# A change to a kernel

A Trainium2 kernel in raw Bass. Each change is traced through the code before it is run; then its result is given, and at the end why.

## The inputs

From the reference program:

~~~python
D_MODEL = 1024
BATCH = 1
SEQ = 1024
DEPTH = 1
DEC_BATCH = 8
DEC_SEQ = 4
PAST_LEN = 1024
PAGE_SIZE = 128
HEAD_DIM = 64
MIX_W = D_MODEL
N_HEADS = MIX_W // HEAD_DIM
H_FOX = N_HEADS // 2
H_NSA = N_HEADS - H_FOX
NSA_KV = 2
NSA_GH = H_NSA // NSA_KV
FOX_W = H_FOX * HEAD_DIM
NSA_W = H_NSA * HEAD_DIM
KV_W = NSA_KV * HEAD_DIM
CMP_LEN = 32
CMP_STRIDE = 16
CMP_HID = 4 * HEAD_DIM
SEL_LEN = 64
N_SELECT = 16
WINDOW = 512
Q_BLOCK = 128
N_BUCKETS = 32
MAX_DISTANCE = 128
D_FF = ((8 * D_MODEL // 3 + 127) // 128) * 128
CONV_W = 3
FORGET_BIAS = 4.0
IN_COLS = 3 * FOX_W + H_FOX + NSA_W + 6 * KV_W + 3 * H_NSA
EPS = 1e-6
NEG = -1e30
TINY = 1e-30
FORCE_SCORE = 1e4
SCALE = HEAD_DIM ** -0.5
kernel_name = 'hymba_fox_nsa_convffn_step'
_drawn_inputs = setup_inputs
def setup_inputs(seed: int = 0) -> dict:
    key = jax.random.key(seed)
    ks = jax.random.split(key, 24)
    n_pages = PAST_LEN // PAGE_SIZE
    n_used = DEC_BATCH * n_pages
    n_pool = n_used + max(1, n_used // 4)
    w_buf = min(WINDOW, PAST_LEN)
    def nrm(k, shape, s=1.0):
        return s * jax.random.normal(k, shape, jnp.float32)
    page_table = jax.random.permutation(ks[0], n_pool)[:n_used].reshape(DEC_BATCH, n_pages).astype(jnp.int32)
    return {
        'x_prompt': nrm(ks[1], (BATCH, SEQ, D_MODEL)),
        'x_sample': nrm(ks[2], (DEC_BATCH, DEC_SEQ, D_MODEL)),
        'cache_fox_kv': nrm(ks[3], (DEPTH, n_pool, PAGE_SIZE, 2, H_FOX, HEAD_DIM)),
        'cache_fox_logf': jax.nn.log_sigmoid(FORGET_BIAS + nrm(ks[4], (DEPTH, n_pool, PAGE_SIZE, H_FOX))),
        'cache_nsa_kv': nrm(ks[5], (DEPTH, n_pool, PAGE_SIZE, 4, NSA_KV, HEAD_DIM)),
        'state_win_kv': nrm(ks[6], (DEPTH, DEC_BATCH, w_buf, 2, NSA_KV, HEAD_DIM)),
        'state_conv': nrm(ks[7], (DEPTH, DEC_BATCH, CONV_W - 1, D_FF)),
        'page_table': page_table,
        'norm1_g': 1.0 + nrm(ks[8], (DEPTH, D_MODEL), 0.05),
        'w_in': nrm(ks[9], (DEPTH, D_MODEL, IN_COLS), D_MODEL ** -0.5),
        'b_forget': FORGET_BIAS + nrm(ks[10], (DEPTH, H_FOX), 0.1),
        'cmp_pos': nrm(ks[11], (DEPTH, 2, CMP_LEN, HEAD_DIM), 0.1),
        'cmp_w1': nrm(ks[12], (DEPTH, 2, CMP_LEN * HEAD_DIM, CMP_HID), (CMP_LEN * HEAD_DIM) ** -0.5),
        'cmp_b1': nrm(ks[13], (DEPTH, 2, CMP_HID), 0.01),
        'cmp_w2': nrm(ks[14], (DEPTH, 2, CMP_HID, HEAD_DIM), CMP_HID ** -0.5),
        'out_norm_g': 1.0 + nrm(ks[15], (DEPTH, MIX_W), 0.05),
        'w_out': nrm(ks[16], (DEPTH, MIX_W, D_MODEL), MIX_W ** -0.5),
        'norm2_g': 1.0 + nrm(ks[17], (DEPTH, D_MODEL), 0.05),
        'w_gu': nrm(ks[18], (DEPTH, D_MODEL, 2 * D_FF), D_MODEL ** -0.5),
        'conv_w': nrm(ks[19], (DEPTH, CONV_W, D_FF), CONV_W ** -0.5),
        'conv_b': nrm(ks[20], (DEPTH, D_FF), 0.01),
        'w_down': nrm(ks[21], (DEPTH, D_FF, D_MODEL), D_FF ** -0.5),
        'rel_bias': nrm(ks[22], (N_BUCKETS, H_NSA), 0.3),
        'final_norm_g': 1.0 + nrm(ks[23], (D_MODEL,), 0.05),
    }
def setup_inputs(seed=0):
    import zlib
    import numpy as np
    out = dict(_drawn_inputs(seed))
    spreads = {}
    factors = {'cmp_b1': 6.128, 'conv_b': 8.0}
    for name, (base, spread) in spreads.items():
        noise = np.random.default_rng([zlib.crc32(name.encode()), seed]).standard_normal(out[name].shape)
        drawn = base * np.exp(spread * noise) if base else spread * noise
        out[name] = jnp.asarray(drawn.astype(out[name].dtype))
    for name, factor in factors.items():
        out[name] = (out[name] * factor).astype(out[name].dtype)
    return out
~~~

## The kernel

This version passes the check below. Parts that the changes do not touch are left out, as marked.

~~~python
import math
from contextlib import ExitStack
import numpy as np
import concourse.bass as bass
from concourse import mybir
F32 = mybir.dt.float32
BF16 = mybir.dt.bfloat16
FR = mybir.dt.float32r
I32 = mybir.dt.int32
ALU = mybir.AluOpType
ACT = mybir.ActivationFunctionType
AX = mybir.AxisListType.X
ds = bass.ds
P = 128
D = 1024
T = 1024
NB, NQ = 8, 4
NS = NB * NQ
TT = T + NS
NT = T // P
KD = D // P
# ... lines 22 to 33 left out
NF = FF // P
# ... lines 35 to 37 left out
ROWS = [P] * NT + [NS]
CH = TT // 3
# ... lines 40 to 45 left out
        self.eng, self.sem, self.done, self.at = eng, sem, 0, 0
# ... lines 47 to 60 left out
class Phase:
# ... lines 62 to 66 left out
    def __exit__(self, *a):
        done = self.stack.__exit__(*a)
# ... lines 69 to 72 left out
    def sb(self, name, shape, dt=F32):
        return self.stack.enter_context(self.nc.sbuf_tensor(name, shape, dt))
    def far(self, name, shape, dt=F32):
        return self.stack.enter_context(self.nc.sbuf_tensor(name, shape, dt, side="right"))
    def ps(self, name, shape, dt=F32):
        return self.stack.enter_context(self.nc.psum_tensor(name, shape, dt))
# ... lines 79 to 85 left out
def split_products(pe, out, a, b, at, bt, start, stop):
    pe.matmul(out, a[0][at], b[0][bt], start=start, stop=False)
    pe.matmul(out, a[0][at], b[1][bt], start=False, stop=False)
    return pe.matmul(out, a[1][at], b[0][bt], start=False, stop=stop)
def settled(eng, c):
    eng.sem_inc(c.passed, 1)
def front(c):
# ... lines 93 to 111 left out
    with Phase(nc) as ph:
# ... lines 113 to 151 left out
        s_v = ph.sem("table_copies")
# ... lines 153 to 172 left out
        s_lo = ph.sem("cmp_rows_split")
# ... lines 174 to 178 left out
        s_g = ph.sem("cmp_gelu")
# ... lines 180 to 185 left out
        def load_rows(eng, which, q, part):
# ... lines 187 to 191 left out
            for i in range(4):
                p = 4 * part + i
                side = slice((p % 2) * 64, (p % 2) * 64 + 64)
# ... lines 195 to 203 left out
        def _(sp):
# ... lines 205 to 229 left out
            sp.wait_ge(s_v, 6)
# ... lines 231 to 279 left out
        def _(pe):
            def turn(t):
# ... lines 282 to 287 left out
                if n >= 2:
                    pe.wait_ge(s_lo, n - 1)
# ... lines 290 to 295 left out
            def products(m):
                b, k, a = steps[m]
                S = seqs(b)
                between = list(during[m])
                if m == 0:
                    pe.wait_ge(s_pad, 6)
                if a == 0:
                    pe.wait_ge(s_lo, last_of(b, k))
                if m >= 2:
                    pe.wait_ge(s_g, m - 1)
                for j in range(16):
                    if b == 0 and a == 0 and j == 0:
                        pe.wait_ge(s_wd, 2 * k + 1)
                    if b == 0 and a == 0 and j == 8:
                        pe.wait_ge(s_wd, 2 * k + 2)
                    cols = np.s_[:, 0:S, :, j % 8, j // 8:j // 8 + 64]
                    x = [t[cols].rearrange("p s g n -> p (s g) n") for t in xt[k]]
                    dst = hid[m % 2][:, 0:S * G * 64].rearrange("p (x n) -> p x n", n=64)
                    wt = [t[:, k, j, a * P:(a + 1) * P] for t in w1]
                    pe.matmul(dst, wt[0], x[0], start=(j == 0), stop=False)
                    pe.matmul(dst, wt[0], x[1], start=False, stop=False)
                    ins = pe.matmul(dst, wt[1], x[0], start=False, stop=(j == 15))
                    if j % 4 == 1 and between:
                        turn(between.pop(0))
                ins.then_inc(s_hid, 1)
                for t in between:
                    turn(t)
# ... lines 323 to 339 left out
            def outputs(b):
                S = seqs(b)
                pe.wait_ge(s_g, 4 * b + 4)
                if b == 0:
                    pe.wait_ge(s_small, 32)
                    pe.wait_ge(s_v, 8)
# ... lines 346 to 361 left out
            def tables():
                pe.wait_ge(s_ld, 16 * 4)
                pe.matmul(ps_r[0:NBK + 1, :], rel[:, :], rb[:, :], start=True, stop=True).then_inc(s_pe, 1)
                pe.wait_ge(s_v, 1)
                pe.matmul(ps_row[0:H, 0:383], rba[:, :], oh[:, :], start=True, stop=True).then_inc(s_pe, 1)
            def wide_tables():
                pe.wait_ge(s_tl, 32)
                pe.wait_ge(s_v, 5)
# ... lines 370 to 377 left out
            def gathered():
                pe.wait_ge(s_lf, 16)
                pe.wait_ge(s_oh, 2)
                pe.wait_ge(s_v, 6)
# ... lines 382 to 412 left out
        def _(act):
            def round_w1(n):
                k, half = n // 2, n % 2
                act.wait_ge(s_raw[n % 2], 16 * (n // 2 + 1))
                act.activation(w1[0][:, k, 8 * half:8 * half + 8, :], raw[n % 2][:, :, :], ACT.Copy).then_inc(s_wh, 1)
            def round_rows(t):
# ... lines 419 to 423 left out
                act.activation(kept(xt[k][0], s, half), turned(n), ACT.Copy).then_inc(s_hi, 1)
            def gelu(m):
# ... lines 426 to 432 left out
                act.activation(hs[:, 2 * k + a, 0:n], hid[m % 2][:, 0:n], ACT.Gelu_apprx_tanh, bias=c.b1[:, 2 * k + a:2 * k + a + 1]).then_inc(s_g, 1)
# ... lines 434 to 444 left out
            act.activation(pos_s[:, :, :, 0], ps_s[:, 0:32].rearrange("p (k j) -> p k j", k=2), ACT.Copy).then_inc(s_ph, 1)
# ... lines 446 to 459 left out
        def _(dve):
# ... lines 461 to 465 left out
            def rest_rows(t):
# ... lines 467 to 469 left out
                dve.tensor_tensor(kept(xt[k][1], s, half), turned(n), kept(xt[k][0], s, half), ALU.subtract).then_inc(s_lo, 1)
# ... lines 471 to 498 left out
            dve.tensor_scalar(rba[:, :], ps_r[0:NBK + 1, :], one_last[:, 0:1], None, ALU.add).then_inc(s_v, 1)
            dve.wait_ge(s_v, 1)
            for q in range(NQ):
                dve.tensor_copy(rbx[:, q, :, :, q], rba[:, :].rearrange("p (s h) -> p s h", s=1).to_broadcast([NBK + 1, QB, H])).then_inc(s_v, 1)
# ... lines 503 to 505 left out
            dve.tensor_copy(ro[:, :], ps_row[0:H, 0:383]).then_inc(s_v, 1)
            dve.wait_ge(s_pe, 3)
            dve.tensor_copy(c.bias_s[:, :], ps_s[:, 0:451]).then_inc(s_v, 1)
            dve.wait_ge(s_pe, 4)
            dve.tensor_copy(c.cb[:, :, 47:63], ps_c[:, :, :].rearrange("p m h -> p h m")).then_inc(s_v, 1)
# ... lines 511 to 577 left out
def project(c):
# ... lines 579 to 582 left out
    NR = len(ROWS)
# ... lines 584 to 619 left out
    with Phase(nc) as ph:
        ph.far("w_rows_split1_place", [P, 2, KD, 512])
        c.at_kr = nc.sbuf_base
        ws = [split(ph, "w_rows_split0", [P, KD, 512]), c.ws1]
# ... lines 624 to 633 left out
        acc = [ph.ps(f"z_acc{i}", [P, 512]) for i in range(2)]
        tp = [ph.ps(f"z_tp{i}", [P, 4, P]) for i in range(2)]
# ... lines 636 to 640 left out
        s_lo = ph.sem("w_rows_split")
# ... lines 642 to 666 left out
        def _(sp):
# ... lines 668 to 673 left out
            for ci, (kind, col, n) in enumerate(chunks):
                if ci < 2:
                    continue
                sp.wait_ge(s_lo, PIECES * (ci - 1))
# ... lines 678 to 682 left out
            for k in range(2):
                sp.wait_ge(s_lo, PIECES * (5 + k))
# ... lines 685 to 705 left out
        def _(pe):
# ... lines 707 to 726 left out
            def product(s):
# ... lines 728 to 732 left out
                for k in range(KD):
                    if t == 0 and k % KP == 0:
                        pe.wait_ge(s_lo, PIECES * ci + k // KP + 1)
# ... lines 736 to 760 left out
        def _(act):
            def copy(t):
                act.wait_ge(s_nt, t + 1)
                act.activation(c.hT[0][:, :, t * P:t * P + ROWS[t]], ntp[t % 2][:, :, 0:ROWS[t]], ACT.Copy).then_inc(s_nh, 1)
            def rounded(ci, pieces):
# ... lines 766 to 768 left out
                for k in pieces:
                    at = np.s_[:, k * KP:(k + 1) * KP, 0:width(ci)]
                    act.activation(ws[ci % 2][0][at], w[ci % 2][at], ACT.Copy).then_inc(s_hi, 1)
            def evacuated(s):
# ... lines 773 to 786 left out
                if rowwise[s]:
                    rows = ROWS[t]
                    act.activation(z[s % 3][0:rows, 0:width(ci)], acc[s % 2][0:rows, 0:width(ci)], ACT.Copy).then_inc(s_z, 1)
# ... lines 790 to 824 left out
        def _(dve):
# ... lines 826 to 829 left out
            def rest(t):
                dve.wait_ge(s_nh, t + 1)
                at = np.s_[:, :, t * P:t * P + ROWS[t]]
                dve.tensor_tensor(c.hT[1][at], ntp[t % 2][:, :, 0:ROWS[t]], c.hT[0][at], ALU.subtract).then_inc(s_nl, 1)
            def rests(ci, pieces):
                for k in pieces:
                    at = np.s_[:, k * KP:(k + 1) * KP, 0:width(ci)]
                    dve.wait_ge(s_hi, PIECES * ci + k + 1)
                    dve.tensor_tensor(ws[ci % 2][1][at], w[ci % 2][at], ws[ci % 2][0][at], ALU.subtract).then_inc(s_lo, 1)
# ... lines 839 to 846 left out
            def key_copies(n):
# ... lines 848 to 860 left out
                else:
                    dst = {"k_fox": c.kf_new[:, :, :], "nsa": c.ks_new[:, :, :], "win": c.kw_new[:, :, :]}[kind]
                    dve.tensor_copy(dst, tp[n % 2][:, 0:nb, 0:rows]).then_inc(s_kt, 1)
# ... lines 864 to 871 left out
            for s, (ci, t) in enumerate(steps):
# ... lines 873 to 902 left out
                if s == FIRST_Q + 9:
# ... lines 904 to 906 left out
                    dve.tensor_copy(c.lf_new[:, :], lp[2][0:H, 0, 0:NS]).then_inc(s_lf, 1)
# ... lines 908 to 919 left out
        def _(pool):
# ... lines 921 to 941 left out
            for s, (ci, t) in enumerate(steps):
# ... lines 943 to 956 left out
                if s == FIRST_Q + 9:
                    pool.wait_ge(s_lf, 2)
                    pool.dma_start(d["logf_p"][0, 0].rearrange("(t p) h -> p t h", p=P), fl[:, 0:NT, 3, :]).then_inc(s_fo, 16)
                    pool.dma_start(d["logf_s"][0].rearrange("b q h -> (b q) h"), fl[0:NS, NT, 3, :]).then_inc(s_fo, 16)
# ... lines 961 to 1002 left out
def sample_attention(c):
# ... lines 1004 to 1008 left out
    with Phase(nc) as ph:
# ... lines 1010 to 1056 left out
        s_gc = ph.sem("gates_copied")
# ... lines 1058 to 1174 left out
        def _(pe):
            def free(n):
                if n >= 2:
                    pe.wait_ge(s_ev[n % 2], copied_before(n % 2, n))
            def copied(tag):
                n = number[tag]
                for bank in range(2):
                    pe.wait_ge(s_ev[bank], copied_before(bank, n + 1))
# ... lines 1183 to 1221 left out
            def fox_scores(B, k):
# ... lines 1223 to 1233 left out
                if k == 3:
                    new = slice(T, T + NQ)
# ... lines 1236 to 1362 left out
            pe.wait_ge(s_gc, 1)
# ... lines 1364 to 1415 left out
        def _(act):
            def copy(tags):
                for tag in tags:
                    n = number[tag]
                    if n % 2 == 1:
                        act.wait_ge(s_tr, n + 1)
                        act.activation(target(tag), tr[1][:, :].rearrange("p (j n) -> p j n", j=4), ACT.Copy).then_inc(s_ev[1], 1)
# ... lines 1423 to 1453 left out
        def _(dve):
# ... lines 1455 to 1565 left out
            ins.then_inc(s_gc, 1)
            dve.wait_ge(s_gc, 1)
# ... lines 1568 to 1657 left out
def compressed_attention(c, pa):
    nc, d = c.nc, c.d
    with Phase(nc) as ph:
# ... lines 1661 to 1728 left out
        def _(act):
            for x in range(NT + 1):
                if 0 <= x - 1 < NT:
# ... lines 1732 to 1735 left out
                    act.activation(pT[t % 2][:, :, :], T_[t % 2][:, :, :], ACT.Copy).then_inc(s_c, 1)
# ... lines 1737 to 1775 left out
def prompt_attention(c, pa):
# ... lines 1777 to 1808 left out
    freed_by = {n: before for bank in of_bank for before, n in zip(bank, bank[1:])}
    bank_of = {n: i for i, bank in enumerate(of_bank) for n in bank}
    with Phase(nc) as ph:
        q, k, v = pa.q, pa.k, pa.v
        oj = [ph.sb(f"pa_job_out{i}", [P, NT, HD]) for i in range(2)]
        width, bias, s_fb, s_nb = pa.width, pa.bias, pa.s_fb, pa.s_nb
        sc = [ph.sb(f"pa_scores{i}", [P, T]) for i in range(3)]
        pT = [split(ph, f"pa_probs_T{i}", [P, NT + 1, 2, P]) for i in range(2)]
        oT = [ph.sb(f"pa_out_T{i}", [P, 2 * P]) for i in range(2)]
        nm = ph.sb("pa_neg_max", [P, NK])
        sm = ph.sb("pa_sums", [P, NK])
# ... lines 1820 to 1826 stand in the diff
        s_s = ph.sem("pa_scored")
        s_m = ph.sem("pa_biased")
        s_e = ph.sem("pa_exps")
        s_t = ph.sem("pa_turned")
        s_ca = ph.sem("pa_copied_act")
        s_cd = ph.sem("pa_copied_dve")
        s_o = ph.sem("pa_values")
# ... lines 1834 to 1841 left out
        def bank(n):
            return S[chunks[n][0] % 2][:, 512:1024] if spare(n) else PT[bank_of[n]]
# ... lines 1844 to 2025 left out
        def _(act):
            for s in range(NU + 6):
# ... lines 2028 to 2033 left out
                if s >= 6 and s % 2 == 0 and (s - 6) // 2 < NPR:
# ... lines 2035 to 2037 left out
                    act.activation(oT[p % 2][:, :], O[p % 2][:, 0:2 * P], ACT.Copy).then_inc(s_ev, 1)
                if 0 <= s - 2 < NU:
# ... lines 2040 to 2042 left out
                    for n in of_unit[e]:
# ... lines 2044 to 2046 left out
                        act.activation(pT[p % 2][0][:, slot:slot + m, e % 2, :], bank(n)[:, 0:m * P].rearrange("p (m n) -> p m n", n=P),
                                       ACT.Copy).then_inc(s_ca, 1)
            act.activation(rt[:, 0:1], c.one[:, :], ACT.Sqrt)
        @block.vector
        def _(dve):
# ... lines 2052 to 2101 left out
            for s in range(NU + 8):
# ... lines 2103 to 2106 left out
                if 0 <= s - 2 < NU:
                    e = s - 2
                    for n in of_unit[e]:
# ... lines 2110 to 2113 left out
                        dve.tensor_tensor(lo, bank(n)[:, 0:m * P].rearrange("p (m n) -> p m n", n=P), hi, ALU.subtract).then_inc(s_cd, 1)
def output_and_norm(c, oT, wo, gate):
    nc, d = c.nc, c.d
    W = D // 2
    NR = len(ROWS)
    with Phase(nc) as ph:
        raw, x, g1, g2 = c.op_raw, c.op_x, c.op_g1, c.op_g2
        assert nc.sbuf_base == c.at_op
        ph.sb("op_x_place", [P, 3, D])
        xn = ph.sb("op_xn", [P, D])
        ph.sb("op_gains_place", [P, 2, D])
        x_s = ph.sb("op_o_s", [P, D])
        sq1 = ph.sb("op_sq1", [P, D])
        sq2 = ph.sb("op_sq2", [P, D])
# ... lines 2128 to 2134 stand in the diff
        s_wp = ph.sem("w_out_rest_pool")
        s_wd = ph.sem("w_out_rest_dve")
        s_xs = ph.sem("o_s_loaded")
        s_st = [ph.sem(f"op_stored{i}") for i in range(3)]
        s_ss1, s_ms1, s_rt1, s_rr1, s_xn1 = (ph.sem(f"o_{n}") for n in ("squares", "mean", "root", "inverse", "normed"))
        s_t1, s_c1, s_l1 = (ph.sem(f"o_{n}") for n in ("turned", "copied", "rest_kept"))
        s_ss2, s_ms2, s_rt2, s_rr2, s_xn2 = (ph.sem(f"x1_{n}") for n in ("squares", "mean", "root", "inverse", "normed"))
        s_t2, s_c2, s_l2 = (ph.sem(f"x1_{n}") for n in ("turned", "copied", "rest_kept"))
        s_pe = ph.sem("op_products")
        s_v = ph.sem("op_added")
        block = ph.block()
        def o_rows(t, a, b):
            return c.o[:, t, a:b] if t < NT else x_s[0:NS, a:b]
        def turned(tp, t):
            return tp[:, :].rearrange("p (k n) -> p k n", k=KD)[:, :, 0:ROWS[t]]
        def tile(w_, t):
            return oT[w_][:, :, t * P:t * P + ROWS[t]]
        @block.sync
        def _(sp):
            for k in range(4, KD):
# ... lines 2155 to 2157 left out
            sp.dma_start(x_s[0:NS, :], d["os_d"]).then_inc(s_xs, 16)
# ... lines 2159 to 2166 left out
            gate.load(sp, 0)
        @block.tensor
        def _(pe):
            def turn_o(t):
                rows = ROWS[t]
                pe.wait_ge(s_xn1, t + 1)
                if t:
                    pe.wait_ge(s_l1, t)
                for k in range(KD):
                    ins = pe.transpose(tp1[:, k * P:k * P + rows], o_rows(t, k * P, (k + 1) * P), c.ident[0:rows, 0:rows])
                ins.then_inc(s_t1, 1)
            def product(t):
                rows = ROWS[t]
                pe.wait_ge(s_l1, t + 1)
                if t >= 2:
                    pe.wait_ge(s_v, t - 1)
                for k in range(KD):
# ... lines 2184 to 2187 left out
                    for a in range(2):
                        ins = split_products(pe, acc[t % 2][0:rows, a * 512:(a + 1) * 512], oT, wo, np.s_[:, k, t * P:t * P + rows],
                                             np.s_[:, k, a * 512:(a + 1) * 512], k == 0, k == KD - 1)
                ins.then_inc(s_pe, 1)
            def turn_x(t):
                rows = ROWS[t]
                pe.wait_ge(s_xn2, t + 1)
                if t:
                    pe.wait_ge(s_l2, t)
# ... lines 2197 to 2202 stand in the diff
                if 1 <= step <= NR:
# ... lines 2204 to 2209 stand in the diff
                rows = ROWS[t]
                if t == NT:
                    act.wait_ge(s_xs, 16)
                if t:
                    act.wait_ge(s_ss1, 2 * t)
                for k in range(2):
# ... lines 2216 to 2220 left out
            def copy_o(t):
                act.wait_ge(s_t1, t + 1)
                act.activation(tile(0, t), turned(tp1, t), ACT.Copy).then_inc(s_c1, 1)
            def squares_x(t):
                rows = ROWS[t]
                act.wait_ge(s_v, t + 1)
# ... lines 2227 to 2232 left out
            def copy_x(t):
                act.wait_ge(s_t2, t + 1)
                act.activation(tile(0, t), turned(tp2, t), ACT.Copy).then_inc(s_c2, 1)
            def round_w(k):
                act.wait_ge(s_w[k], 16)
                act.activation(wo[0][:, k, :], raw[:, k, :], ACT.Copy).then_inc(s_wh, 1)
# ... lines 2239 to 2243 left out
            for k in range(1, KD):
                round_w(k)
            for step in range(1, NR + 3):
                if step < NR:
                    copy_o(step)
                if 0 <= step - 3 < NR:
                    copy_x(step - 3)
                if 0 <= step - 2 < NR:
                    squares_x(step - 2)
                    root_x(step - 2)
                if step + 1 < NR:
                    squares_o(step + 1)
                    root_o(step + 1)
                if step == NR:
                    gate.round(act, 0)
        @block.vector
        def _(dve):
# ... lines 2261 to 2274 left out
            def rest_o(t):
                dve.wait_ge(s_c1, t + 1)
                dve.tensor_tensor(tile(1, t), turned(tp1, t), tile(0, t), ALU.subtract).then_inc(s_l1, 1)
            def add(t):
# ... lines 2279 to 2281 left out
                dve.tensor_tensor(x[t % 3][0:rows, :], acc[t % 2][0:rows, :], x[t % 3][0:rows, :], ALU.add).then_inc(s_v, 1)
# ... lines 2283 to 2295 left out
            def rest_x(t):
                dve.wait_ge(s_c2, t + 1)
                dve.tensor_tensor(tile(1, t), turned(tp2, t), tile(0, t), ALU.subtract).then_inc(s_l2, 1)
# ... lines 2299 to 2316 left out
        def _(pool):
# ... lines 2318 to 2320 left out
            for t, rows in enumerate(ROWS):
                pool.wait_ge(s_v, t + 1)
# ... lines 2323 to 2327 left out
class GateWeights:
    def __init__(self, c, late, at):
        nc = c.nc
        self.d = c.d["w_gu"][0].rearrange("(k p) n -> p k n", p=P)
        self.w, self.ws = [], []
        for n in ("gate", "up"):
            self.w.append(nc.alloc_sbuf_tensor_at(f"w_{n}", [P, KD, P], F32, offset=at))
            self.ws.append(tuple(nc.alloc_sbuf_tensor_at(f"w_{n}_split_{x}", [P, KD, P], FR, offset=at + (i + 1) * 4 * D)
# ... lines 2336 to 2338 left out
        self.s_w = [late.sem(f"w_{n}_loaded") for n in ("gate", "up")]
        self.s_hi = [late.sem(f"w_{n}_rounded") for n in ("gate", "up")]
        self.s_lo = [late.sem(f"w_{n}_split") for n in ("gate", "up")]
    def load(self, sp, f):
        for side in range(2):
            sp.dma_start(self.w[side][:, :, :], self.d[:, :, ds(f * P + side * FF, P)]).then_inc(self.s_w[side], 16)
    def round(self, act, f):
        for side in range(2):
            act.wait_ge(self.s_w[side], 16 * f + 16)
            act.activation(self.ws[side][0][:, :, :], self.w[side][:, :, :], ACT.Copy).then_inc(self.s_hi[side], 1)
    def rest(self, pool, f):
        for side in range(2):
            pool.wait_ge(self.s_hi[side], f + 1)
            pool.tensor_tensor(self.ws[side][1][:, :, :], self.w[side][:, :, :], self.ws[side][0][:, :, :], ALU.subtract)\
                .then_inc(self.s_lo[side], 1)
class DownAhead:
    def __init__(self, nc, at, s_first):
        HW, HT = D // 2, T // 2
        def place(name, shape, dt=F32):
            nonlocal at
            at, here = at + 4 * math.prod(shape[1:]), at
# ... lines 2360 to 2367 left out
def gate_up(c, hT, act_T, gate, ahead):
    nc, d = c.nc, c.d
    SG = NQ + 2
    with Phase(nc) as ph:
        w, ws, s_w, s_hi, s_lo = gate.w, gate.ws, gate.s_w, gate.s_hi, gate.s_lo
        at = gate.end
        def table(name, shape):
            nonlocal at
            at, here = at + 4 * math.prod(shape[1:]), at
            return nc.alloc_sbuf_tensor_at(name, shape, F32, offset=here)
        GW = 2 + T + NB * SG
# ... lines 2379 to 2382 left out
        NE = (NF + 3) // 4
        LAST = NF - 1
        up_raw = gate.w[1][:, :, :].rearrange("p k n -> p (k n)")
        edge_rows = [t[0:2 + 2 * NB, at:at + 512] for t in (g[0], gc[0], up_raw) for at in (0, 512)]
        cw_rows = table("conv_w_rows", [P, P])
        cw = table("conv_w_T", [P, 4, NF])
# ... lines 2389 to 2395 stand in the diff
        s_et = ph.sem("hist_turned")
        s_ec = ph.sem("hist_copied")
        s_g = ph.sem("gate_products")
        s_u = ph.sem("up_products")
        s_gc = ph.sem("gate_copied")
        s_z = ph.sem("halo_zeroed")
        s_cv = ph.sem("convolved")
        s_si = ph.sem("silu_done")
        s_a = ph.sem("act_done")
# ... lines 2405 to 2414 left out
        def _(sp):
# ... lines 2416 to 2418 left out
            with sp.Fori(1, NF) as f:
                for side in range(2):
                    sp.wait_ge(s_lo[side], f)
                    sp.dma_start(w[side][:, :, :], gate.d[:, :, ds(f * P + side * FF, P)]).then_inc(s_w[side], 16)
            sp.dma_start(ahead.first[:, :, :], d["w_down"][0, 0:2 * P, 0:D // 2].rearrange("(f p) n -> p f n", p=P)).then_inc(ahead.s_first, 16)
            for n in range(NE):
                at = np.s_[n * 512:min(n * 512 + 512, FF)]
# ... lines 2426 to 2431 left out
        def _(pe):
            def tables():
                pe.wait_ge(s_ld, 48)
                pe.transpose(E_[0][:, 0, 0:4 * NF], cw_rows[0:4 * NF, :], c.ident[0:4 * NF, 0:4 * NF]).then_inc(s_et, 1)
                for f in range(NF):
                    if f % 4 == 0:
                        pe.wait_ge(s_ec, f // 4 if f else 1)
                    ins = pe.transpose(E_[(f // 4 + 1) % 2][:, f % 4, 0:2 * NB], rows_io[0:2 * NB, f * P:(f + 1) * P],
# ... lines 2440 to 2462 stand in the diff
                if n == NE - 1:
                    pe.wait_ge(s_ed, 1)
# ... lines 2465 to 2473 stand in the diff
                for k in range(KD):
                    ins = split_products(pe, U_[:, n, 0:CH], ws[1], hT, np.s_[:, k, :],
                                         np.s_[:, k, n * CH:(n + 1) * CH], k == 0, k == KD - 1)
                    if k == KD - 1:
                        ins.then_inc(s_ul, 1)
                    if n == 0 and k in (3, KD - 1):
# ... lines 2480 to 2485 left out
        def _(act):
            act.sem_inc(s_gc, 1)
            act.sem_inc(s_g, 1)
            act.sem_inc(s_u, 1)
            act.wait_ge(s_z, 2)
            act.wait_ge(s_ec, NE + 1)
            def rounded(f):
                for side, used in enumerate((s_g, s_u)):
                    act.wait_ge(s_w[side], 16 * f + 16)
                    act.wait_ge(used, f + 1)
                    act.activation(ws[side][0][:, :, :], w[side][:, :, :], ACT.Copy).then_inc(s_hi[side], 1)
            def gate_columns(f, b):
# ... lines 2498 to 2506 stand in the diff
            def columns(f, b):
                gate_columns(f, b)
                silu(f, b)
            columns(0, 0)
            rounded(1)
            columns(1, 1)
# ... lines 2513 to 2516 left out
            rounded(LAST - 1)
            columns(LAST - 1, 0)
            rounded(LAST)
            gate_columns(LAST, 1)
            act.wait_ge(s_a, LAST + 1)
            act.wait_ge(s_lo[1], LAST + 1)
            for n in range(NE):
                m = min(4, NF - 4 * n)
                act.wait_ge(s_xt, n + 1)
                act.activation(edge_rows[n][:, 0:m * P], E_[n % 2][0:2 + 2 * NB, 0:m, :].rearrange("p a n -> p (a n)"), ACT.Copy).then_inc(s_xc, 1)
            silu(LAST, 1)
            act.wait_ge(ahead.s_first, 16)
            act.activation(ahead.ws0[0][:, :], ahead.first[:, 0, :], ACT.Copy).then_inc(s_ph, 1)
            act.wait_ge(s_pa, 1)
            act.activation(ahead.a_s0[0][:, :], ahead.a_sum[0][:, :], ACT.Copy).then_inc(s_ph, 1)
        @block.vector
        def _(dve):
# ... lines 2534 to 2544 left out
            dve.sem_inc(s_a, 1)
            chain = Chain(dve, s_ch)
            def convolved(f, b):
                k = cwn[b]
                new = g[b][:, 2 + T:].rearrange("p (b r) -> p b r", b=NB)
                out = gc[b][:, T:].rearrange("p (b q) -> p b q", q=NQ)
                dve.wait_ge(s_a, f + 1)
                dve.tensor_copy(k[:, :], cw[:, :, ds(f, 1)].rearrange("p w a -> p (w a)"))
                chain(dve.tensor_copy(new[:, :, 0:2], hist[:, ds(f, 1), :].rearrange("p a (b r) -> p (a b) r", r=2)))
                dve.wait_ge(s_gc, f + 2)
                dve.tensor_copy(edge[:, ds(f, 1), 0:2].rearrange("p a r -> p (a r)"), g[b][:, T:T + 2])
                ins = dve.tensor_copy(edge[:, ds(f, 1), 2:].rearrange("p a (b r) -> p (a b) r", r=2), new[:, :, NQ:SG])
                if type(f) is int and f == LAST:
# ... lines 2558 to 2570 left out
            def multiplied(f, b):
                dve.wait_ge(s_u, f + 2)
                dve.tensor_tensor(act_T[:, ds(f, 1), :].rearrange("p a (m n) -> p (a m) n", m=3),
                                  gc[b].rearrange("p (m n) -> p m n", m=3), U_[:, :, 0:CH], ALU.mult).then_inc(s_a, 1)
# ... lines 2575 to 2594 left out
        def _(pool):
            with pool.Fori(1, NF) as f:
                for side in range(2):
                    pool.wait_ge(s_hi[side], f + 1)
                    pool.tensor_tensor(ws[side][1][:, :, :], w[side][:, :, :], ws[side][0][:, :, :], ALU.subtract).then_inc(s_lo[side], 1)
            pool.wait_ge(s_g, NF + 1)
# ... lines 2601 to 2612 left out
def down(c, act_T, ahead):
    nc, d = c.nc, c.d
    HW, HT, HF = D // 2, T // 2, NF // 2
# ... lines 2616 to 2624 left out
    with Phase(nc) as ph:
# ... lines 2626 to 2628 left out
        ws = [ahead.ws0] + [split(ph, f"w_down_split{i}", [P, HW]) for i in range(1, 3)]
# ... lines 2630 to 2634 left out
        acc = [ph.ps(f"y_acc{i}", [P, HW]) for i in range(7)]
# ... lines 2636 to 2639 left out
        s_g = ph.sem("final_gain_loaded")
# ... lines 2641 to 2643 left out
        s_lo = ph.sem("down_split")
# ... lines 2645 to 2649 left out
        s_v = ph.sem("down_added")
# ... lines 2651 to 2696 left out
        def bank(p, i):
# ... lines 2698 to 2705 left out
        def _(sp):
            for p in range(NPD):
                for n, (k0, m) in enumerate(CHUNKS):
# ... lines 2709 to 2711 left out
                    if at > RB:
                        q, o = (at - RB) // NCH, (at - RB) % NCH
                        last = q * HF + CHUNKS[o][0] + CHUNKS[o][1] - 1
                        sp.wait_ge(s_lo, 2 * (last + 1))
# ... lines 2716 to 2724 left out
                    if at == 8:
                        sp.dma_start(y[0:NS, NT, :], d["x1_d"][T:TT, :]).then_inc(s_xs, 16)
                        sp.dma_start(g[:, :], d["final_norm_g"].rearrange("(a n) -> a n", a=1).to_broadcast([P, D])).then_inc(s_g, 16)
# ... lines 2728 to 2737 left out
        def _(pe):
# ... lines 2739 to 2749 left out
            for s, (p, k) in enumerate(steps):
                pe.wait_ge(s_lo, 2 * s + 2)
                for i in range(NPAIR):
                    if k == 0 and p * NPAIR + i >= 7:
                        pe.wait_ge(s_v, p * NPAIR + i - 6)
# ... lines 2755 to 2762 left out
                if p == 3 and k in (4, 7):
# ... lines 2764 to 2769 left out
                    pe.matmul(acc_s[0:NS, :], sum4[:, :], parts[:, ch, :], start=True, stop=True).then_inc(s_st2, 1)
        @block.scalar
        def _(act):
            act.wait_ge(s_z, 1)
            done = 0
            def square(t, slot, a, b):
                nonlocal done
                rows = ROWS[t]
                if done:
                    act.wait_ge(s_sq, done)
# ... lines 2780 to 2783 left out
            for s, (p, k) in enumerate(steps):
# ... lines 2785 to 2792 left out
                act.activation(ws[s % 3][0][:, :], w_of(s), ACT.Copy).then_inc(s_hi, 1)
                if A_DVE[p]:
                    act.wait_ge(s_as, sum(A_DVE[q] for q, _ in steps[:s + 1]))
                act.activation(a_s[s % 3][0][:, :], a_of(s), ACT.Copy).then_inc(s_hi, 1)
                if p == 5 and k in SQUARES_AT:
                    t = SQUARES_AT[k]
                    if t < NT:
                        act.wait_ge(s_v, 4 * NPAIR + t - NPAIR + 1)
# ... lines 2801 to 2806 left out
                if p == 6 and k in (3, 5, 7, 9):
                    t = T1_TILES[k // 2 - 1]
                    act.wait_ge(s_v, 5 * NPAIR + t + 1)
                    square(t, 4, HW, D)
            for i, t in enumerate(T1_TILES):
                act.wait_ge(s_v, 6 * NPAIR + i + 1)
# ... lines 2813 to 2816 left out
            for i, t in enumerate(T1_TILES):
                act.wait_ge(s_yg, i + 1)
                act.activation(y[:, t, HW:D], y[:, t, HW:D], ACT.Copy, scale=ss[:, 3, t:t + 1]).then_inc(s_yr, 1)
        @block.vector
        def _(dve):
            dve.memset(ss[:, :, :], 0.0).then_inc(s_z, 1)
            dve.tensor_reduce(sum4[:, :], c.ident[:, :].rearrange("p (a n) -> p n a", n=NS), AX, ALU.add).then_inc(s_z, 1)
            def sum_a(s):
                p, k = steps[s]
                if A_DVE[p] and s >= 2:
                    dve.wait_ge(s_lo, 2 * (s - 2) + 2)
                    combine(dve, a_sum[s % 2][:, :], a_raw(p, k, 0), a_raw(p, k, 1), PRODUCTS[p][0][1][1]).then_inc(s_as, 1)
            def add(p, i):
# ... lines 2830 to 2836 left out
                ins.then_inc(s_v, 1)
# ... lines 2838 to 2841 left out
            def sample_rows(ch):
# ... lines 2843 to 2846 left out
                dve.tensor_tensor(dst, dst, acc_s[0:NS, :], ALU.add).then_inc(s_sy, 1)
# ... lines 2848 to 2850 left out
            def inverses(grp, a, b):
# ... lines 2852 to 2854 left out
                if grp == 0:
                    dve.wait_ge(s_g, 16)
# ... lines 2857 to 2860 left out
            for _ in range(2):
                dve.sem_inc(s_lo, 1)
                dve.sem_inc(s_as, 1)
            for s, (p, k) in enumerate(steps):
# ... lines 2865 to 2869 left out
                dve.tensor_tensor(ws[s % 3][1][:, :], w_of(s), ws[s % 3][0][:, :], ALU.subtract).then_inc(s_lo, 1)
                dve.wait_ge(s_hi, 2 * s + 2)
                dve.tensor_tensor(a_s[s % 3][1][:, :], a_of(s), a_s[s % 3][0][:, :], ALU.subtract).then_inc(s_lo, 1)
# ... lines 2873 to 2900 left out
        def _(pool):
            for s, (p, k) in enumerate(steps):
                if W_POOL[p]:
                    w_loaded(pool, p, k)
                    pool.wait_ge(s_lo, 2 * (s - 2) + 1)
# ... lines 2906 to 2976 left out
def build(nc, d):
    c = Ctx(nc, d)
    with Phase(nc) as top, nc.allow_non_contiguous_dma(reason="small tables of single elements"):
# ... lines 2980 to 2985 left out
        with Phase(nc) as mix:
# ... lines 2987 to 2994 left out
            with Phase(nc) as keep:
# ... lines 2996 to 3000 left out
                c.q_smp = keep.sb("q_smp", [P, 2, 4, NS])
                c.kf_new = keep.sb("kf_new", [P, 4, NS])
                c.ks_new = keep.sb("ks_new", [P, 1, NS])
                c.kw_new = keep.sb("kw_new", [P, 1, NS])
                c.lf_new = keep.sb("lf_new", [H, NS])
# ... lines 3006 to 3020 left out
                keep.far("w_rows_place", [P, 2, KD, 512])
                with Phase(nc) as ph:
                    c.hT = split(ph, "h_T", [P, KD, TT])
# ... lines 3024 to 3028 left out
            late = Phase(nc)
            late.__enter__()
            c.o = late.far("o_prompt", [P, NT, D])
            at_o = nc.sbuf_top
            c.at_op = nc.sbuf_base
            c.at_wo_lo = at_o - 2 * 4 * KD * TT - 2 * 4 * KD * D
            op = lambda i: c.at_op + i * 4 * D
            c.op_x = [nc.alloc_sbuf_tensor_at(f"op_x{i}", [P, D], F32, offset=op(i)) for i in range(3)]
            c.op_g1 = nc.alloc_sbuf_tensor_at("out_gain", [P, D], F32, offset=op(4))
            c.op_g2 = nc.alloc_sbuf_tensor_at("norm2_gain", [P, D], F32, offset=op(5))
            c.op_raw = nc.alloc_sbuf_tensor_at("w_out_raw", [P, KD, D], F32, offset=c.at_wo_lo)
            c.s_g1, c.s_g2 = late.sem("out_gain_loaded"), late.sem("norm2_gain_loaded")
            c.s_wo = [late.sem(f"w_out_loaded{k}") for k in range(KD)]
            c.s_opx = [late.sem(f"op_x_loaded{i}") for i in range(3)]
# ... lines 3043 to 3048 stand in the diff
            with Phase(nc) as ph:
                wo = ph.far("w_out_split_hi", [P, KD, D], FR), ph.far("w_out_split_lo", [P, KD, D], FR)
                assert c.at_wo_lo == nc.sbuf_top
                output_and_norm(c, oT, wo, gate)
        with Phase(nc) as ph:
            act_T = ph.sb("act_T", [P, NF, TT])
            s_first = ph.sem("w_down_first_loaded")
            ahead = DownAhead(nc, at_o, s_first)
            gate_up(c, oT, act_T, gate, ahead)
            late.__exit__(None, None, None)
# ... lines 3059 to 3067 left out
_SCRATCH = [("qfs_d", (2, H, HD, T)), ("qns_d", (2, H, HD, T)), ("kf_d", (2, H, HD, T)), ("qn_d", (H, HD, T)),
            ("ks_d", (2, G, HD, T)), ("kw_d", (2, G, HD, T)), ("vw_d", (T, G * HD)),
            ("nc_d", (H, T)), ("rep_d", (H, P, 383)), ("tb_d", (H, P, 256)), ("os_d", (NS, D)), ("or_d", (2, QR, HD)),
# ... lines 3071 to 3090 left out
~~~

## The check

Each version is built for the chip and then run in the instruction-level simulator with its race detector on. The run must end, and the outputs must be finite and agree with the reference within bounds. A version can fail by a data race, a semaphore race, a deadlock, NaN or inf, wrong values, a read of memory that it has not written, or a refusal by the build. The simulator fills memory that was never written with NaN and refuses most reads of bytes that still belong to an earlier tile. The race detector takes semaphore waits and drains, with what follows from them, as order. Queue order serves between TensorE's matmuls and transposes, except in the row-tile case below; on another engine it does not order a compute instruction's write after an earlier compute instruction's read, whatever the distance. It also counts as data races, when nothing orders them, two engines on one PSUM bank and 32-partition quadrant, reads included; two matmuls from different row tiles of one tiling mode into one bank and quadrant; and two Pool instructions in which different Q7 cores both read or both write the same 16 partitions, the cores being counted from each operand's start partition. A wait on an engine's compute instruction covers its earlier compute instructions. Most reads of SBUF or PSUM bytes last written under another tensor's name are refused, padding included.

## Change 1, to the kernel above

~~~diff
--- before.py
+++ after.py
@@ -1820,7 +1820,7 @@
         co = ph.sb("pa_coef", [P, NJ * NT])
         rt = ph.sb("pa_root", [P, 8])
         S = [ph.ps(f"pa_s{i}", [P, T]) for i in range(2)]
-        PT = [ph.ps(f"pa_t{i}", [P, 4 * P]) for i in range(2)]
+        PT = [c.tp[:, i, :] for i in range(2)]
         O = [ph.ps(f"pa_o{i}", [P, 512]) for i in range(2)]
         s_z = ph.sem("pa_zeroed")
         s_wc = ph.sem("window_carried")
@@ -2128,7 +2128,7 @@
         st1 = [ph.sb(f"op_{n}1", [P, NR, 2]) for n in ("ss", "ms", "rt", "rr")]
         st2 = [ph.sb(f"op_{n}2", [P, NR]) for n in ("ss", "ms", "rt", "rr")]
         acc = [ph.ps(f"op_acc{i}", [P, D]) for i in range(2)]
-        tp1 = ph.ps("op_tp1", [P, D])
+        tp1 = c.tp[:, :, :].rearrange("p a n -> p (a n)")
         tp2 = ph.ps("op_tp2", [P, D])
         s_g1, s_g2, s_w, s_x = c.s_g1, c.s_g2, c.s_wo, c.s_opx
         s_wh = ph.sem("w_out_rounded")
@@ -2197,6 +2197,13 @@
                 for k in range(KD):
                     ins = pe.transpose(tp2[:, k * P:k * P + rows], xn[0:rows, k * P:(k + 1) * P], c.ident[0:rows, 0:rows])
                 ins.then_inc(s_t2, 1)
+            def first_gate(n):
+                bank = c.tp[:, n, 0:CH]
+                pe.wait_ge(gate.s_lo[0], 1)
+                pe.wait_ge(s_l1, NR)
+                pe.wait_ge(s_l2, math.ceil((n + 1) * CH / P))
+                for k in range(KD):
+                    split_products(pe, bank, gate.ws[0], oT, np.s_[:, k, :], np.s_[:, k, n * CH:(n + 1) * CH], k == 0, k == KD - 1)
             for step in range(NR + 2):
                 if step < NR:
                     turn_o(step)
@@ -2204,6 +2211,9 @@
                     product(step - 1)
                 if step >= 2:
                     turn_x(step - 2)
+                if step == NR:
+                    first_gate(0)
+            first_gate(1)
         @block.scalar
         def _(act):
             def squares_o(t):
@@ -2389,7 +2399,8 @@
         cwn = [ph.sb(f"conv_w_now{i}", [P, 4]) for i in range(2)]
         hist = table("hist_T", [P, NF, 2 * NB])
         edge = table("edge_T", [P, NF, 2 + 2 * NB])
-        G_ = ph.ps("gate_acc", [P, 3, 512])
+        G2 = ph.ps("gate_acc_last", [P, 512])
+        G_ = [c.tp[:, 0, :], c.tp[:, 1, :], G2[:, :]]
         U_ = ph.ps("up_acc", [P, 3, 512])
         E_ = [ph.ps(f"edge_ps{i}", [P, 4, P]) for i in range(2)]
         s_ld = ph.sem("conv_tables_loaded")
@@ -2440,23 +2451,27 @@
                                        c.ident[0:2 * NB, 0:2 * NB])
                     if f % 4 == 3 or f == NF - 1:
                         ins.then_inc(s_et, 1)
-            def products(f, side, acc, sem, free):
+            def gate_bank(n):
+                return G_[n][:, 0:CH]
+            def up_bank(n):
+                return U_[:, n, 0:CH]
+            def products(f, side, acc, sem, free, done=0):
                 pe.wait_ge(s_lo[side], f + 1)
                 pe.wait_ge(free, f + 1)
-                for n in range(3):
+                for n in range(done, 3):
                     for k in range(KD):
-                        ins = split_products(pe, acc[:, n, 0:CH], ws[side], hT, np.s_[:, k, :],
+                        ins = split_products(pe, acc(n), ws[side], hT, np.s_[:, k, :],
                                              np.s_[:, k, n * CH:(n + 1) * CH], k == 0, k == KD - 1)
                 ins.then_inc(sem, 1)
-            products(0, 0, G_, s_g, s_gc)
+            products(0, 0, gate_bank, s_g, s_gc, 2)
             tables()
-            products(0, 1, U_, s_u, s_a)
-            products(1, 0, G_, s_g, s_gc)
-            products(1, 1, U_, s_u, s_a)
+            products(0, 1, up_bank, s_u, s_a)
+            products(1, 0, gate_bank, s_g, s_gc)
+            products(1, 1, up_bank, s_u, s_a)
             with pe.Fori(1, NF // 2 - 1) as i:
                 for b in range(2):
-                    products(2 * i + b, 0, G_, s_g, s_gc)
-                    products(2 * i + b, 1, U_, s_u, s_a)
+                    products(2 * i + b, 0, gate_bank, s_g, s_gc)
+                    products(2 * i + b, 1, up_bank, s_u, s_a)
             def turn_edges(n):
                 if n >= 2:
                     pe.wait_ge(s_xc, n - 1)
@@ -2465,9 +2480,9 @@
                 for f in range(4 * n, min(4 * n + 4, NF)):
                     ins = pe.transpose(E_[n % 2][0:2 + 2 * NB, f % 4, :], edge[:, f, :], c.ident[:, :])
                 ins.then_inc(s_xt, 1)
-            products(LAST - 1, 0, G_, s_g, s_gc)
-            products(LAST - 1, 1, U_, s_u, s_a)
-            products(LAST, 0, G_, s_g, s_gc)
+            products(LAST - 1, 0, gate_bank, s_g, s_gc)
+            products(LAST - 1, 1, up_bank, s_u, s_a)
+            products(LAST, 0, gate_bank, s_g, s_gc)
             pe.wait_ge(s_lo[1], LAST + 1)
             pe.wait_ge(s_a, LAST + 1)
             for n in range(3):
@@ -2498,9 +2513,9 @@
                 act.wait_ge(s_g, f + 2)
                 act.wait_ge(s_cv, f + 1)
                 new = g[b][:, 2 + T:].rearrange("p (b r) -> p b r", b=NB)
-                act.activation(g[b][:, 2:2 + 2 * CH].rearrange("p (a n) -> p a n", a=2), G_[:, 0:2, 0:CH], ACT.Copy)
-                act.activation(g[b][:, 2 + 2 * CH:2 + T], G_[:, 2, 0:CH - NS], ACT.Copy)
-                act.activation(new[:, :, 2:SG], G_[:, 2, CH - NS:CH].rearrange("p (b q) -> p b q", q=NQ), ACT.Copy).then_inc(s_gc, 1)
+                act.activation(g[b][:, 2:2 + 2 * CH].rearrange("p (a n) -> p a n", a=2), c.tp[:, :, 0:CH], ACT.Copy)
+                act.activation(g[b][:, 2 + 2 * CH:2 + T], G2[:, 0:CH - NS], ACT.Copy)
+                act.activation(new[:, :, 2:SG], G2[:, CH - NS:CH].rearrange("p (b q) -> p b q", q=NQ), ACT.Copy).then_inc(s_gc, 1)
             def silu(f, b):
                 act.wait_ge(s_cv, f + 2)
                 act.activation(gc[b], gc[b], ACT.Silu).then_inc(s_si, 1)
@@ -3043,6 +3058,7 @@
             with Phase(nc) as inputs:
                 pa = AttentionInputs(c, inputs)
                 compressed_attention(c, pa)
+                c.tp = late.ps("turned_rows", [P, 2, 512])
                 prompt_attention(c, pa)
             gate = GateWeights(c, late, at_o)
             oT = late.far("o_T_hi", [P, KD, TT], FR), late.far("o_T_lo", [P, KD, TT], FR)
~~~

### Trace

1. The diff, hunk by hunk.
- Hunk 1: `PT` in `prompt_attention` becomes two views `c.tp[:, i, :]`, one 512-column fp32 bank each.
- Hunk 2: `tp1` in `output_and_norm` becomes `c.tp` flattened to [P, 1024].
- Hunk 3: new `first_gate(n)`: matmuls into `c.tp[:, n, 0:CH]` from `gate.ws[0]` and `oT`, with waits on `gate.s_lo[0]`, `s_l1`, `s_l2`, and no increment.
- Hunk 4: `first_gate(0)` at step NR, `first_gate(1)` after the loop.
- Hunk 5: `G_` becomes `c.tp` banks 0 and 1 plus a new one-bank `G2`.
- Hunk 6: `products` takes a function for the bank and `done`; the f = 0 gate product starts at n = 2.
- Hunk 7: the tail calls use `gate_bank` and `up_bank`.
- Hunk 8: `gate_columns` reads `c.tp[:, :, 0:CH]` and `G2`.
- Hunk 9: `c.tp = late.ps("turned_rows", [P, 2, 512])`, allocated after `compressed_attention`.

2. Numbers. TT = 1056, CH = 352, NR = 9, KD = 8, and ROWS is eight tiles of 128 and one of 32. Each output of 352 fp32 columns fits one bank of 512.

3. PSUM space. Do the eight banks suffice?
- `prompt_attention`: `c.tp` 2, `S` 2 × 2 = 4, `O` 2, total 8.
- `output_and_norm`: `c.tp` 2, `acc` 4, `tp2` 2, total 8.
- `gate_up`: `c.tp` 2, `G2` 1, `U_` 3, `E_` 2, total 8.
- `down` has `acc` 7 plus `acc_s`; `late.__exit__` follows `gate_up` directly, which frees `c.tp`. The call of `down` is in left-out lines after that.
- The allocation happens inside `inputs` on the `late` stack. `compressed_attention` has closed its own phase by then. Whether `AttentionInputs` holds PSUM is left out, but the passing version already fills 8 banks in `prompt_attention`, so it holds none. No printed line exceeds the space.

4. First writer under the new name. In `prompt_attention`, `bank(n)` returns `PT[bank_of[n]]` unless `spare(n)`, and the readers slice `bank(n)[:, 0:m * P]`; slicing a view works as slicing the tensor. The two views are separate banks as before, so the `freed_by` waits keep their meaning. In `output_and_norm`, `turn_o(t)` writes `tp1[:, k * P:k * P + rows]` before `copy_o` and `rest_o` read the same columns, behind `s_t1` and `s_c1`. The merge "p a n -> p (a n)" is contiguous. Every read has a writer under "turned_rows".

5. `first_gate(0)`, write after read on bank 0. The last readers of `tp1` are `copy_o(8)` on ScalarE and `rest_o(8)` on VectorE. `pe.wait_ge(s_l1, NR)` asks for 9, raised by `rest_o(8)`, which itself follows `dve.wait_ge(s_c1, 9)`. Both readers are therefore finished. `product(8)` waited for the same value just before. Nothing touches `tp1` again in this phase, so both banks are free for n = 0 and n = 1.

6. The moving operand. `oT` first holds the normed attention output, then tile t is overwritten by `copy_x(t)` and `rest_x(t)`.
- n = 0: columns 0 to 351, ceil(352/128) = 3, tiles 0, 1, 2 (columns to 383).
- n = 1: columns 352 to 703, ceil(704/128) = ceil(5.5) = 6, tiles up to 5 (columns to 767).
`s_l2` ≥ m means `rest_x(m - 1)` finished, after `s_c2` ≥ m, so both halves are written. At step 9 `turn_x(7)` has already waited for `s_l2` ≥ 7. The concurrent writers `copy_x(7)`, `copy_x(8)`, `rest_x(7)`, `rest_x(8)` touch columns 896 and up, disjoint from 0 to 703. The operand is the right data.

7. The stationary operand and a possible cycle. `gate.s_lo[0]` ≥ 1 needs `gate.rest(pool, 0)`, which needs `gate.round(act, 0)`. Does that depend on TensorE work queued after `first_gate(0)`?
- ScalarE step 8: `copy_o(8)`, `copy_x(5)`, `squares_x(6)`, `root_x(6)`.
- ScalarE step 9: `copy_x(6)` needs `turn_x(6)` (PE step 8); `squares_x(7)` needs `s_v` ≥ 8, that is `add(7)` after `product(7)` (PE step 8); then `gate.round(act, 0)`.
- PE step 9: `product(8)`, `turn_x(7)`, then `first_gate(0)`. `turn_x(7)` needs `s_xn2` ≥ 8, which follows `root_x(7)` at ScalarE step 9, ahead of the round, and needs nothing later on PE.
- The round waits for `gate.load(sp, 0)`, the last item on the sync queue; the waits before it (lines 2159 to 2166) are left out.
- Pool's loop waits `s_v` ≥ t + 1 up to 9, which needs `add(8)` after `product(8)`, issued before `first_gate(0)`. The VectorE order (2299 to 2316) and the position of `gate.rest` (2323 to 2327) are left out. `gate_up` runs its own rests only over `Fori(1, NF)` and starts `rounded` at 1, so the f = 0 rest sits outside that loop.
Only `turn_x(8)` stands behind `first_gate(0)` on PE, and only `copy_x(8)` and `rest_x(8)` visibly depend on it. A cycle would need `add(8)` or the pool rest behind those; the printed lines show none.

8. Accumulation flags. Each group has `start=(k == 0)` on its first matmul and `stop` at k = 7. The Trainium skill, page "PSUM — Partial Sum Buffer", states that a first matmul clears the written-bits of its own bank only. The 24 matmuls of `first_gate(0)` are issued together, and `turn_x(8)` that follows writes `tp2`, other banks. No group is interleaved in one bank.

9. Crossing into `gate_up`. The results in `c.tp` carry no increment of their own. `products(0, 0, gate_bank, s_g, s_gc, 2)` runs n = 2 into `G2` and ends in `ins.then_inc(sem, 1)`. `s_g` is 1 from `act.sem_inc`, so `gate_columns(0, 0)` with `act.wait_ge(s_g, f + 2)` = 2 waits for that matmul. The Trainium skill, page "TensorE: Matmul & The Clock Gate", states that matmuls start and end in program order, and the check lets a wait on a compute instruction cover the engine's earlier compute instructions. All are full 128-row matmuls, so no row tiles differ. The read of banks 0 and 1 is ordered, and the tensor name is unchanged across the phases.

10. Later trips. For f = 1, `pe.wait_ge(free, f + 1)` asks `s_gc` ≥ 2: the initial 1 plus the third activation of `gate_columns(0, 0)`, which covers the two before it. For f = LAST the wait is LAST + 1, met by `gate_columns(LAST - 1)`. Increment counts on `s_g` are unchanged, one per call.

11. Overwrite of `gate.ws[0]`. `rounded(1)` writes `ws[0][0]` after `act.wait_ge(used, 2)` on `s_g`, which covers the `first_gate` reads through step 9's argument. The pool's rewrite of `ws[0][1]` waits `s_hi` ≥ 2, after that.

12. Shapes. `c.tp[:, :, 0:CH]` is [P, 2, 352], matching the `a=2` view of `g[b]`; `G2[:, 0:320]` fills 1024 − 704 = 320 columns; `G2[:, 320:352]` is 8 × 4. ScalarE may read PSUM, and only it reads `G_` in the printed lines. The repeated wait for `s_lo[0]` ≥ 1 in `gate_up` is on a value already waited for in `first_gate`.

13. Weighing. No printed line gives a fault. The riskiest new access is the write of `first_gate` over `tp1`, closed by `pe.wait_ge(s_l1, NR)`, with the later read closed by `act.wait_ge(s_g, f + 2)`. The residual risks are a cycle through the unseen pool and VectorE order, and the allocation order of `c.tp`. The forecast is a pass.

Verdict before the run: it passes the check (chance of passing: 80 in 100).

### Result

The version passed the check.

## Why change 1 passed

A near version read memory that it had not written, or went out of bounds:

~~~text
RuntimeError: Attempt to read data for psum tensor gate_acc (id: 37) accessed memory that's potentially conflicting with
  - op_acc1 (line 78, 
~~~

From that version to this one (the hunks that bear on the fault; 4 others are left out):

~~~diff
--- before.py
+++ after.py
@@ -2129,5 +2129,5 @@
         st2 = [ph.sb(f"op_{n}2", [P, NR]) for n in ("ss", "ms", "rt", "rr")]
         acc = [ph.ps(f"op_acc{i}", [P, D]) for i in range(2)]
-        tp1 = ph.ps("op_tp1", [P, D])
+        tp1 = c.tp[:, :, :].rearrange("p a n -> p (a n)")
         tp2 = ph.ps("op_tp2", [P, D])
         s_g1, s_g2, s_w, s_x = c.s_g1, c.s_g2, c.s_wo, c.s_opx
@@ -2199,7 +2199,6 @@
                 ins.then_inc(s_t2, 1)
             def first_gate(n):
-                bank = acc[1][:, 512:512 + CH] if n == 0 else tp1[:, 0:CH]
+                bank = c.tp[:, n, 0:CH]
                 pe.wait_ge(gate.s_lo[0], 1)
-                pe.wait_ge(s_v, NT)
                 pe.wait_ge(s_l1, NR)
                 pe.wait_ge(s_l2, math.ceil((n + 1) * CH / P))
@@ -2401,6 +2400,7 @@
         hist = table("hist_T", [P, NF, 2 * NB])
         edge = table("edge_T", [P, NF, 2 + 2 * NB])
+        G2 = ph.ps("gate_acc_last", [P, 512])
+        G_ = [c.tp[:, 0, :], c.tp[:, 1, :], G2[:, :]]
         U_ = ph.ps("up_acc", [P, 3, 512])
-        G_ = ph.ps("gate_acc", [P, 3, 512])
         E_ = [ph.ps(f"edge_ps{i}", [P, 4, P]) for i in range(2)]
         s_ld = ph.sem("conv_tables_loaded")
@@ -2510,7 +2514,7 @@
                 act.wait_ge(s_cv, f + 1)
                 new = g[b][:, 2 + T:].rearrange("p (b r) -> p b r", b=NB)
-                act.activation(g[b][:, 2:2 + 2 * CH].rearrange("p (a n) -> p a n", a=2), G_[:, 0:2, 0:CH], ACT.Copy)
-                act.activation(g[b][:, 2 + 2 * CH:2 + T], G_[:, 2, 0:CH - NS], ACT.Copy)
-                act.activation(new[:, :, 2:SG], G_[:, 2, CH - NS:CH].rearrange("p (b q) -> p b q", q=NQ), ACT.Copy).then_inc(s_gc, 1)
+                act.activation(g[b][:, 2:2 + 2 * CH].rearrange("p (a n) -> p a n", a=2), c.tp[:, :, 0:CH], ACT.Copy)
+                act.activation(g[b][:, 2 + 2 * CH:2 + T], G2[:, 0:CH - NS], ACT.Copy)
+                act.activation(new[:, :, 2:SG], G2[:, CH - NS:CH].rearrange("p (b q) -> p b q", q=NQ), ACT.Copy).then_inc(s_gc, 1)
             def silu(f, b):
                 act.wait_ge(s_cv, f + 2)
@@ -3055,4 +3059,5 @@
                 pa = AttentionInputs(c, inputs)
                 compressed_attention(c, pa)
+                c.tp = late.ps("turned_rows", [P, 2, 512])
                 prompt_attention(c, pa)
             gate = GateWeights(c, late, at_o)
~~~

The change leaves two thirds of the f = 0 gate product in PSUM across a phase boundary. `first_gate(n)` writes it in `output_and_norm`, the `products` call with `done` = 2 skips those banks, and `gate_columns(0, 0)` reads them in `gate_up`. The deciding rule comes from the check, not from a skill page: most reads of bytes last written under another tensor's name are refused.

It holds because `c.tp = late.ps("turned_rows", [P, 2, 512])` lives on `late` until after `gate_up`. The write `bank = c.tp[:, n, 0:CH]` and the read `c.tp[:, :, 0:CH]` use that one tensor. `pe.wait_ge(s_l1, NR)` orders the write after the readers of `tp1`, and `act.wait_ge(s_g, f + 2)` orders the read.

The near version wrote `acc[1][:, 512:512 + CH]` and `tp1[:, 0:CH]`, then read `G_[:, 0:2, 0:CH]` from a new tensor, "gate_acc", laid over the same banks. The message names gate_acc against op_acc1. It names no instruction; the reader is likely the first activation of `gate_columns(0, 0)`. In the kernel before the change that read was safe because `products` wrote all three banks of "gate_acc" itself. Neither version was run on the chip.

The trace in hindsight. Step 9 decided it: "the tensor name is unchanged across the phases", with `s_g` ≥ 2. Step 13 ranked the overwrite of `tp1` riskiest and left the name out, though the near version failed on the name.

Step 7 has one false claim: "Only `turn_x(8)` stands behind `first_gate(0)` on PE". `first_gate(1)` follows too; it increments nothing and no TensorE work stands behind it in this block, so it adds no cycle.

Step 3 rested on left-out lines for `down`, step 4 for the transposes into `bank(n)` and on a guess about slicing views, step 7 for `s_xn2`, `gate.rest` and the VectorE order. The pass settles both doubts of step 13 for the simulator: no cycle arose, and the allocation of `c.tp` built.

To carry over. When a change moves a product into an earlier phase and leaves its result in PSUM, check that writer and reader use one tensor whose allocation outlives both phases. The check refuses most reads through a new tensor that merely lands on the same banks.
